# A change to a kernel

A Trainium2 kernel in raw Bass. Each change is traced through the code before it is run; then its result is given, and at the end why.

## The inputs

From the reference program:

~~~python
D_MODEL = 1024
BATCH = 1
SEQ = 512
DEPTH = 1
DEC_BATCH = 1
DEC_SEQ = 32
PAST_LEN = 512
CHUNK = 64
D_LRU = 1024
LRU_BLOCKS = 16
LRU_BW = D_LRU // LRU_BLOCKS
LRU_C = 8.0
CONV_W = 4
M_HEADS = 4
M_HD = 256
D_M = M_HEADS * M_HD
CONV_CH = D_LRU + 2 * D_M
IN_COLS = CONV_CH + 2 * D_M + 2 * M_HEADS + 2 * D_MODEL
N_GROUPS = 4
EXP_PER_GROUP = 4
N_EXPERTS = N_GROUPS * EXP_PER_GROUP
TOP_K_IN_GROUP = 2
D_EXPERT = 512
EPS = 1e-6
kernel_name = "hawk_mlstm_hmoe_streaming_step"
~~~

The reference program's inputs, by name, type and shape:

~~~text
x_prompt: float32 [1, 512, 1024]
x_sample: float32 [1, 32, 1024]
state_conv: float32 [1, 1, 3, 3072]
state_lru: float32 [1, 1, 1024]
state_mlstm_C: float32 [1, 1, 4, 256, 256]
state_mlstm_n: float32 [1, 1, 4, 256]
state_mlstm_m: float32 [1, 1, 4]
g_mix: float32 [1, 1024]
w_in: float32 [1, 1024, 7176]
b_igate: float32 [1, 4]
b_fgate: float32 [1, 4]
conv_w: float32 [1, 4, 3072]
conv_b: float32 [1, 3072]
lru_wr: float32 [1, 16, 64, 64]
lru_br: float32 [1, 1024]
lru_wi: float32 [1, 16, 64, 64]
lru_bi: float32 [1, 1024]
lru_lambda: float32 [1, 1024]
m_gn: float32 [1, 1024]
w_pa: float32 [1, 1024, 1024]
w_pb: float32 [1, 1024, 1024]
w_out: float32 [1, 1024, 1024]
g_ffn: float32 [1, 1024]
w_group: float32 [1, 1024, 4]
b_group: float32 [1, 4]
w_erouter: float32 [1, 4, 1024, 4]
b_erouter: float32 [1, 4, 4]
w_gate: float32 [1, 16, 1024, 512]
w_up: float32 [1, 16, 1024, 512]
w_down: float32 [1, 16, 512, 1024]
g_final: float32 [1024]
~~~

## The kernel

This version passes the check below. Parts that the changes do not touch are left out, as marked.

~~~python
from contextlib import ExitStack, contextmanager
import concourse.bass as bass
from concourse import mybir
P = 128
F32 = mybir.dt.float32
F32R = mybir.dt.float32r
BF16 = mybir.dt.bfloat16
I32 = mybir.dt.int32
U32 = mybir.dt.uint32
ALU = mybir.AluOpType
ACT = mybir.ActivationFunctionType
AX = mybir.AxisListType
ds = bass.ds
class Steps:
    def __init__(self, eng, sem):
        self.eng, self.sem, self.base, self.n = eng, sem, 0, 0
    def do(self, ins):
        self.n += 1
        ins.then_inc(self.sem, 1)
    def wait(self):
        self.eng.wait_ge(self.sem, self.base + self.n)
    def link(self, ins):
        self.do(ins)
        self.wait()
    @contextmanager
    def loop(self, count, per, start=0):
        base = self.base + self.n
        with self.eng.Fori(start, start + count) as i:
            self.base, self.n = i * per + (base - start * per), 0
            yield i
        assert self.n == per, f"{self.n} steps in the body, not {per}"
        self.base, self.n = base + count * per, 0
# ... lines 33 to 37 left out
):
    D = x_prompt.shape[2]
    LP, LS = x_prompt.shape[1], x_sample.shape[1]
    N = LP + LS
    HB = N // 2
    KT = D // P
    JP = LP // P
    J = JP + 1
# ... lines 46 to 54 left out
    NG, EG = w_erouter.shape[1], w_erouter.shape[3]
    NE, F = w_gate.shape[1], w_gate.shape[3]
    FT = F // P
    NR = NG + NG * EG
# ... lines 59 to 65 stand in the diff
    win = w_in[0].rearrange("(k p) n -> p k n", p=P)
    wpa = w_pa[0].rearrange("(k p) n -> p k n", p=P)
    wpb = w_pb[0].rearrange("(k p) n -> p k n", p=P)
    wout = w_out[0].rearrange("(k p) n -> p k n", p=P)
# ... lines 70 to 84 left out
    with ExitStack() as ctx:
        def sem(name):
            return ctx.enter_context(nc.semaphore(name))
        def dram(name, shape, dt):
# ... lines 89 to 95 stand in the diff
        def cut(name, n):
            cuts[name] = size[0]
            size[0] += -(-n // 8) * 8
        for name, n in (
            ("xh", KT * N), ("xl", KT * N), ("xpad", P - LS), ("w", RS * 2 * KT * P),
# ... lines 101 to 107 left out
            ("small", 96), ("sig", 2 * N), ("counts", NE + EXTRA + 2 + P),
        ):
            cut(name, n)
        base = -(-nc.sbuf_base // 32) * 32
        rounded = ctx.enter_context(nc.sbuf_tensor("MEM_R", [P, size[0]], F32R))
        plain = nc.alloc_sbuf_tensor_at("MEM", [P, size[0]], F32, offset=base)
        def source(tensor, name, *dims, plus=0):
# ... lines 115 to 117 left out
            v = nc.alloc_sbuf_tensor_at(tensor, [P, n], F32, offset=base + 4 * (cuts[name] + plus))[:, :]
            return v if len(dims) == 1 else v.rearrange("p (a b) -> p a b", a=dims[0])
        def at(name, *dims, plus=0, mem=plain):
# ... lines 121 to 123 left out
            v = mem[:, cuts[name] + plus:cuts[name] + plus + n]
# ... lines 125 to 138 left out
        xh, xl = parts("xh", KT, N)
        xflat = [at("xh", KT * N + P - LS, plus=m * KT * N, mem=rounded) for m in range(2)]
# ... lines 141 to 143 left out
        assert cuts["en"] == cuts["mb"] + H * N
# ... lines 145 to 173 left out
        row = {n: at("tmp", N, plus=m * N)[0:H] for m, n in enumerate(["i", "lf", "b"])}
        f_rows, f_abs = (at("tmp", N, plus=m * N)[32:32 + H] for m in range(2))
        row |= {n: at("og", N, plus=m * N)[0:H] for m, n in enumerate(["g", "M"])}
        row |= {n: at("v", N, plus=m * N)[0:H] for m, n in enumerate(["mt", "t1"])}
        row |= {n: at("rs", N, plus=m * N)[0:H] for m, n in enumerate(["wk", "ex"])}
        inter_row = at("nout", LS)[0:H]
        mout = at("small", 2, plus=0)[0:H]
        b_i, m0 = (at("small", 1, plus=2 + m)[0:H] for m in range(2))
        b_f = at("small", 1, plus=4)[32:32 + H]
        eps = at("small", 1, plus=6)
        warm = at("small", 1, plus=64)
        ssq = at("small", J, plus=8)
        rstd = at("small", J, plus=14)
        newt = at("small", J, plus=48)
        cl = at("small", KT, plus=20)
        ltmp = at("small", KT, plus=28)
        neg_last = at("small", 2, plus=36)[0:H]
        x_junk = at("en", D)
        x2_junk = at("rs", D // 2)
        zeros = at("my", D, plus=(KT - 2) * N)
# ... lines 194 to 205 left out
        assert cuts["qs"] + KT * 2 * LS <= cuts["ident"]
        late0 = 4 * KT * N - 2 * H * N
        sig2 = [at("sig", N, plus=m * N) for m in range(2)]
        mrg_in = [source(f"MERGED{m}", "q", N, plus=late0 + m * N) for m in range(2)]
        assert cuts["q"] + late0 + 2 * N <= cuts["ident"]
        x2 = at("xh", J, D)
        gffn = at("xh", D, plus=J * D)
        gfin = at("xh", D, plus=J * D + D)
        wr = at("xh", KT, NR, plus=J * D + 2 * D)
        brt = at("xh", NR, plus=J * D + 2 * D + KT * NR)
        CH = MC * F
        raw_at = [cuts["mb"] + c * CH for c in range(6)]
        split_at = [cuts["w"] + c * 2 * CH for c in range(4)] + [raw_at[5] + CH + m * 2 * CH for m in range(2)]
        rows_at, tail_at = split_at[3] + 2 * CH - cuts["w"], split_at[5] + 2 * CH - cuts["w"]
        assert cuts["w"] + rows_at + 2 * KT * P + F <= raw_at[0] and cuts["w"] + tail_at + F <= cuts["ident"]
        chunk_dims = [(MC, F)] * 4 + [(FT // 2, D)] * 2
        moe_hl = [parts("w", *dims, plus=a - cuts["w"]) for a, dims in zip(split_at, chunk_dims)]
        moe_raw = [source(f"CHUNK{c}", "w", *dims, plus=raw_at[c] - cuts["w"]) for c, dims in enumerate(chunk_dims)]
        at0 = split_at[4] - cuts["q"]
        def late(plus, *dims, mem=plain):
            return at("q", *dims, plus=at0 + plus, mem=mem)
        assert cuts["q"] + at0 + J * D + 2 * D + 2 * N <= cuts["ident"]
        T = late(0, J, D)
        tT = late(J * D, 2, D)
        o = [J * D + 2 * D + KT * NR + NR]
        def small(*dims):
            n = 1
            for d in dims:
                n *= d
            got = at("xh", *dims, plus=o[0])
            o[0] += n
            assert o[0] <= cuts["w"] - cuts["xh"], o[0]
# ... lines 238 to 244 stand in the diff
        A12, tp12 = small(2, J, NE), small(2, J, NE)
        ne, ext, xex, xin = small(NE), small(NE), small(NE), small(NE)
        ssqp, half_ms = small(J, 2), small(J)
        tot = small(1)
        ioe = small(EXTRA)
        cmp8 = small(EXTRA, NE)
        te = small(TAB)
        tok_in, tok_first = small(J), small(J)
        io_tab, io_rank = at("counts", TAB), at("counts", P, plus=TAB)
        NX = TAB - NE
        bf_words = nc.alloc_sbuf_tensor_at("AT", [P, 2 * 2 * N], BF16, offset=base + 4 * (cuts["q"] + at0 + J * D + 2 * D))
        at_rank = [bf_words[:, m * J * P:(m + 1) * J * P].rearrange("p (j n) -> p j n", j=J) for m in range(2)]
        bf0 = 2 * J * P
        at_tile = bf_words[:, bf0:bf0 + 4 * J * NE].rearrange("p (m j n) -> p m j n", m=2, j=J)
        at_extra = bf_words[:, bf0:bf0 + 4 * J * NX].rearrange("p (m j n) -> p m j n", m=2, j=J)
        bf0 += 4 * J * NE
        ones_b, tri_b = bf_words[:, bf0:bf0 + P], bf_words[:, bf0 + P:bf0 + 2 * P]
# ... lines 262 to 274 stand in the diff
        hid = at("w", F, plus=rows_at + 2 * KT * P)
        sg = at("w", F, plus=tail_at)
        hidT = parts("xh", FT, P, plus=J * D)
        yt = at("sig", D)
        idcur = at("small", 2, plus=60).bitcast(U32)
        assert cuts["v1"] + D <= cuts["cols"] and cuts["sig"] + D <= cuts["counts"]
        ya, yb = at("w", J, D), at("w", J, D, plus=J * D)
        last_hl = [parts("w", FT // 2, D, plus=a - cuts["w"]) for a in split_at[0:2]]
# ... lines 283 to 285 left out
        assert 4 * D <= 2 * CH and 2 * N <= CH
        fin = x2
        PJ = ctx.enter_context(nc.psum_tensor("PJ", [P, 4, 512], F32))
        MS = ctx.enter_context(nc.psum_tensor("MS", [P, 2, 512], F32))
        NM = ctx.enter_context(nc.psum_tensor("NM", [P, 2, 512], F32))
# ... lines 291 to 295 left out
        small_out, rows_zeroed, waits_passed = sem("small_out"), sem("rows_zeroed"), sem("waits_passed")
        ms_full, ms_free, pj_full, pj_free = sem("ms_full"), sem("ms_free"), sem("pj_full"), sem("pj_free")
        nm_full, nm_free = sem("nm_full"), sem("nm_free")
        steps_v, steps_a, steps_p = sem("steps_v"), sem("steps_a"), sem("steps_p")
# ... lines 300 to 319 left out
        choices_ready, cum_done, places_ready, slots_done, route_ready = (
            sem(n) for n in ("choices_ready", "cum_done", "places_ready", "slots_done", "route_ready"))
        chunk_in, chunk_hi, chunk_lo, chunk_used = (
            [sem(f"chunk_{what}{c}") for c in range(6)] for what in ("in", "hi", "lo", "used"))
        xg_in, xT_full, xT_hi, xgT_ready = sem("xg_in"), sem("xT_full"), sem("xT_hi"), sem("xgT_ready")
# ... lines 325 to 331 stand in the diff
            sem(n) for n in ("sum_ready", "sum_squares", "fin_root", "fin_out"))
        fin_ready = [sem(f"fin_ready{j}") for j in range(J)]
        rows_of = [P] * JP + [LS]
        CONSTS, LATE_CONSTS = [0], [0]
        NCONST, NLATE = 12, 13
        ORDER = [JP] + list(range(JP))
        HALF = D // 2
# ... lines 339 to 345 left out
        def tok(j):
            return slice(P * j, P * j + rows_of[j])
        def part_a(hd):
            return PJ_A0 if isinstance(hd, int) and hd == 0 else hd * PJ_HEAD + (PJ_LOOP - PJ_HEAD)
# ... lines 350 to 363 left out
        def out_bank(j):
            return PJ[0:rows_of[j], j, :] if j < JP else NM[0:rows_of[j], 1, :]
        out_low = NM[LS:2 * LS, 1, :]
        def await_step(eng, semaphore, value):
            eng.wait_ge(semaphore, value)
            eng.sem_inc(waits_passed, 1)
        def three_passes(pe, out, w, x, first, last):
            for n, (a, b) in enumerate(THREE):
# ... lines 372 to 375 left out
        def _(sp):
            def group(cols, w_slot):
                sp.dma_start(raw[w_slot], win[:, :, cols]).then_inc(raw_in[w_slot], 16)
            for j in range(J):
                src = x_prompt[0, tok(j), :] if j < JP else x_sample[0]
                sp.dma_start(x_in[0:rows_of[j], j, :], src).then_inc(x_in_landed[j], 16)
# ... lines 382 to 398 left out
            def load_group(hd, g, wait=True):
                if wait:
                    await_step(sp, pj_full, group_used(hd, g - RS) if g >= RS else group_used(hd - 1, g - RS + NGR))
                group(ds(GROUPS[g] + hd * CT * P, P), g % RS)
            def load_gates(hd):
                for m, w in enumerate((lru_wr, lru_wi)):
# ... lines 405 to 412 left out
            def store_state(hd, evicted=14):
                await_step(sp, ms_free, hd * MS_HEAD + (MS_PRE + 2 + evicted))
                for m, (dC, dn) in enumerate(((p_C, p_n), (s_C, s_n))):
# ... lines 416 to 418 left out
                load_group(0, g, wait=False)
            sp.wait_ge(consts, NCONST)
            load_gates(0)
            load_state(0)
# ... lines 423 to 429 stand in the diff
                load_group(0, g)
            for g in range(RS - 2):
                load_group(1, g)
            def head_loads(hd, ahead):
                for g in range(RS - 2, NGR):
                    load_group(hd, g)
                    if g == RS - 1:
                        await_step(sp, pj_full, hd * PJ_HEAD + (PJ_B0 - PJ_HEAD + 10))
# ... lines 438 to 461 left out
            def mix_loads(n):
                for m in (1, 2, 3):
                    await_step(sp, mix_full, n * 4 + (m - 3))
                    load_mix(n, m)
            for m in (1, 2, 3):
                await_step(sp, mix_full, m + 1 + (m == 3))
# ... lines 468 to 470 left out
            with sp.Fori(2, NCT2 - 1) as n:
                mix_loads(n)
                await_step(sp, mix_full, n * 4 + 1)
# ... lines 474 to 501 left out
            def loads(cs, tile, e):
                for c in cs:
                    await_step(sp, chunk_lo[c], tile)
# ... lines 505 to 510 left out
            last = sp.value_load(last_i[0:1, 0:1], min_val=NE - 1, max_val=TILES - 1)
            with sp.Fori(2, TILES) as i:
                with sp.If(i + 1 < last):
                    e_next = sp.value_load(te_i[0:1, ds(i + 1, 1)], min_val=0, max_val=NE - 1)
# ... lines 515 to 518 left out
            for j in ORDER:
                sp.wait_ge(fin_ready[j], 1)
                dst = y_prompt[0, P * j:P * (j + 1), :] if j < JP else y_sample[0]
                sp.dma_start(dst, fin[0:rows_of[j], j, :]).then_inc(fin_out, 16)
            sp.wait_ge(fin_out, 16 * J)
        @block.gpsimd
        def _(pool):
# ... lines 526 to 544 left out
            const(pool.affine_select(out=tri, in_=ones, compare_op=ALU.is_gt, fill=0.0, base=0,
                                     pattern=[[1, P]], channel_multiplier=-1))
            const(pool.affine_select(out=sel, in_=sel, compare_op=ALU.is_equal, fill=0.0, base=0,
                                     pattern=[[1, H], [0, P]], channel_multiplier=-1))
            def low(w, slot):
                await_step(pool, hi_done, w + 1)
                hi, lo = hl[slot]
                tt(lo, raw[slot], hi.bitcast(F32), ALU.subtract).then_inc(lo_done, 1)
            def low_group(hd, g):
                low(hd * NGR + (1 + g), g % RS)
            def masks(hd):
                for j in range(J):
                    await_step(pool, dexp_ready, hd * J + (j + 1))
                    d = dp[:, j, P * j:P * j + P] if j < JP else dp[0:LS, j, 0:LS]
                    pool.affine_select(out=d, in_=d, compare_op=ALU.is_ge, fill=0.0, base=0,
                                       pattern=[[1, rows_of[j]]], channel_multiplier=-1).then_inc(masked, 1)
            pool.wait_ge(rows_scanned, 1)
            for m, dst in enumerate((p_m, s_m)):
# ... lines 563 to 574 left out
            for m, half in enumerate(halves):
                pool.wait_ge(branch_hi, 1 + m)
                tt(branch[0][1][:, half], lru_y[:, half], branch[0][0][:, half].bitcast(F32), ALU.subtract).then_inc(branch_split[0], 1)
# ... lines 578 to 585 left out
            def count(out, pattern, mult=0):
                late_const(pool.iota(out, pattern=pattern, base=0, channel_multiplier=mult, allow_small_or_imprecise_dtypes=True))
            pool.wait_ge(mix_full, 4 * NCT2)
            count(io4, [[0, J], [1, NG]])
            count(ioe, [[1, EXTRA]])
            count(te, [[1, TAB]])
            count(tok_in, [[0, J]], 1)
            count(tok_first, [[P, J]])
            count(io_tab, [[1, TAB]])
# ... lines 595 to 600 left out
            for x in (tok_in, tok_first):
                late_const(pool.affine_select(out=x, in_=x, compare_op=ALU.is_ge, fill=0.0, base=N - 1,
# ... lines 603 to 611 left out
            for u, j in enumerate(ORDER):
                pool.wait_ge(t_ready, u + 1)
                pool.dma_start(t_dram[tok(j), :], T[0:rows_of[j], j, :]).then_inc(t_out, 16)
            def gather_rows(index):
                pool.indirect_dma_start(out=xg, out_offset=None, in_=t_dram,
                                        in_offset=bass.IndirectOffsetOnAxis(ap=index, axis=0)).then_inc(xg_in, 16)
            def gather(col):
                pool.tensor_copy(idcur[:, 0:1], ids[:, ds(col, 1)]).then_inc(steps_p, 1)
                await_step(pool, steps_p, col - 1)
# ... lines 621 to 623 left out
            gather_rows(ids[:, 0:1])
            pool.wait_ge(xT_full, 1)
            gather_rows(ids[:, 1:2])
            def stage(i):
# ... lines 628 to 649 stand in the diff
                    n = rows_of[j]
                    if m:
                        pool.wait_ge(ya_in[j], 16)
                    pool.indirect_dma_start(out=x2[0:n, j, :], out_offset=None, in_=y_dram,
                                            in_offset=bass.IndirectOffsetOnAxis(ap=slot_i[0:n, m, j:j + 1], axis=0),
# ... lines 655 to 657 left out
        def _(act):
# ... lines 659 to 663 left out
            for batch in X_BATCHES:
                for j in batch:
                    n = rows_of[j]
                    act.wait_ge(x_in_landed[j], 16)
                    st.link(act.activation(x_junk[0:n], x_in[0:n, j, :], ACT.Square, accum_out=ssq[0:n, j:j + 1]))
# ... lines 669 to 676 left out
            for j in range(J):
                n = rows_of[j]
                for half in range(2):
                    u = 2 * j + half
                    act.wait_ge(ms_full, u + 1)
                    act.copy(xh[:, 4 * half:4 * half + 4, tok(j)], MS[:, half, :].rearrange("p (m n) -> p m n", m=4)[:, :, 0:n])\
# ... lines 683 to 689 left out
            st.link(act.activation(ltmp, lam, ACT.Abs))
            st.link(act.activation(ltmp, ltmp, ACT.Exp, scale=-1.0))
# ... lines 692 to 695 left out
            gates_of = PJ[:, 2:4, 0:HB]
# ... lines 697 to 699 left out
            st.link(act.activation(f_abs, f_rows, ACT.Abs))
            st.link(act.activation(f_abs, f_abs, ACT.Exp, scale=-1.0))
# ... lines 702 to 707 left out
            def pj(u):
                return PJ[:, 2 * (u % 2):2 * (u % 2) + 2, :]
# ... lines 710 to 728 left out
            def squares(hd):
                act.wait_ge(nm_full, hd + 1)
                act.wait_ge(ms_free, hd * MS_HEAD + (MS_PRE + 2 + 11))
                act.activation(sq[:, :, 0:LP], NM[:, :, 0:LP], ACT.Square)
# ... lines 733 to 736 left out
            def second_part(hd, inputs=(4, 5)):
# ... lines 738 to 745 left out
                if isinstance(hd, int) and hd == 0:
# ... lines 747 to 752 left out
                    act.sem_inc(ms_free, 2)
# ... lines 754 to 757 left out
                def gates(c):
                    for m, name in enumerate(("br", "bi")):
# ... lines 760 to 792 left out
            for m, src in enumerate((row["M"], row["ex"])):
# ... lines 794 to 807 left out
            with act.Fori(1, H) as hd:
# ... lines 809 to 814 left out
                weights_exp(hd)
                to_conv(hd, 3)
                high_group(hd, 7)
                sigmoid_qk(hd, 2)
# ... lines 819 to 825 stand in the diff
            def gate(n, m):
                high_mix(n, m + 3)
                act.wait_ge(mix_full, n * 4 + (m + 1))
                if not (isinstance(n, int) and n == 0):
# ... lines 830 to 838 left out
            for m, kts in enumerate(by_head):
# ... lines 840 to 852 left out
            def x2_square(u, half):
                j, cols = ORDER[u], slice(half * HALF, (half + 1) * HALF)
                n = rows_of[j]
# ... lines 856 to 859 left out
            def turned_x2(u, half):
                n = rows_of[ORDER[u]]
# ... lines 862 to 866 left out
            def finish_x2(u):
                j = ORDER[u]
                n = rows_of[j]
# ... lines 870 to 884 left out
            def high_chunk(c, i):
                act.wait_ge(chunk_in[c], i * 16 + 16)
                if not (isinstance(i, int) and i == 0):
# ... lines 888 to 893 left out
                act.wait_ge(xT_full, n)
                act.copy(xgT[0].rearrange("p k n -> p (k n)"), MS.rearrange("p a n -> p (a n)")).then_inc(xT_hi, 1)
            def result(i):
                act.wait_ge(chunk_used[5], i)
# ... lines 898 to 904 stand in the diff
                act.activation(sg, PJ[:, 0, :], ACT.Sigmoid).then_inc(sg_ready, 1)
            def turned_hidden(i):
# ... lines 907 to 913 stand in the diff
            act.activation(dv, dv, ACT.Exp).then_inc(routing_exps, 1)
            act.activation(warm, eps, ACT.Sigmoid)
            high_chunk(0, 1)
            gate(0)
# ... lines 918 to 926 left out
            def stage(i):
                high_chunk(0, i + 1)
                gate(i)
                high_chunk(1, i + 1)
                high_chunk(2, i + 1)
# ... lines 932 to 944 stand in the diff
                    stage(i)
            gate(last)
            for c in (4, 5):
                act.wait_ge(chunk_in[c], last * 16 + 16)
                await_step(act, chunk_used[c - 4], last + 1)
                act.copy(last_hl[c - 4][0], moe_raw[c]).then_inc(chunk_hi[c], 1)
            act.wait_ge(hT_full, last + 1)
            act.copy(last_hT[0].rearrange("p f n -> p (f n)"), NM[:, 0, :]).then_inc(hT_hi, 1)
            act.activation(warm, eps, ACT.Sqrt)
            for c in range(2):
                await_step(act, chunk_lo[c], last + 1)
            act.wait_ge(chunk_used[5], last)
            act.activation(y_hl[0][0], PJ[:, 2:4, :].rearrange("p a n -> p (a n)"), ACT.Copy,
                           scale=slot_w[:, ds(last - 1, 1)]).then_inc(y_hi, 1)
            for half in range(2):
                act.wait_ge(last_full, half + 1)
                act.activation(y_hl[1][0][:, 512 * half:512 * half + 512], PJ[:, half, :], ACT.Copy,
                               scale=slot_w[:, ds(last, 1)]).then_inc(y_hi, 1)
            for group in FIN_SETS:
                for u in group:
                    j = ORDER[u]
                    n = rows_of[j]
# ... lines 967 to 972 left out
        def _(pe):
# ... lines 974 to 979 left out
            def pj(u):
                return PJ[:, 2 * (u % 2):2 * (u % 2) + 2, :]
            pe.wait_ge(gmix_in, 16)
            for half in range(2):
                spread = pe.matmul(NM[:, half, :], ones[0:1, :], gm_row[:, half * HALF:(half + 1) * HALF], start=True, stop=True)
            spread.then_inc(gmix_spread, 1)
            for j in range(J):
                n = rows_of[j]
# ... lines 988 to 1004 left out
            def project(hd, g):
# ... lines 1006 to 1008 left out
                columns(b, g % RS, hd * NGR + (1 + g), (xh, xl), pj_full)
# ... lines 1010 to 1022 left out
            columns(pj(1), RS - 1, 0, (xh, xl), pj_full)
            def second_part(hd):
# ... lines 1025 to 1027 left out
                if isinstance(hd, int) and hd == 0:
                    gate_columns()
                await_step(pe, bd_in, hd * 64 + 64)
# ... lines 1031 to 1158 left out
            def out_pass(u, kt, half):
                j, c = ORDER[u], half * 4 + kt // 2
                cols = slice((kt % 2) * HALF, (kt % 2 + 1) * HALF)
                if j == JP:
                    hi, lo = (hl[out_slot(c)][a].rearrange("p k n -> p (k n)")[:, cols] for a in range(2))
                    if kt == 0:
                        pe.matmul(NM[0:2 * LS, 1, :], merged_s[:, kt, :], hi, start=True, stop=False)
                    ins = pe.matmul(out_bank(j), merged_s[:, kt, 0:LS], lo, start=False, stop=False)
                    if kt:
                        ins = pe.matmul(NM[0:2 * LS, 1, :], merged_s[:, kt, :], hi, start=False, stop=kt == KT - 1)
# ... lines 1169 to 1172 left out
            for kt in range(KT):
                pe.wait_ge(merged_split, kt + 2)
                pe.wait_ge(lo_done, W_OUT + kt // 2 + 1)
                for u in range(J):
                    if kt == 0 and u:
                        pe.wait_ge(mul_done, 2 * (NCT2 - 1) + 1 + (ORDER[u] >= 2))
# ... lines 1179 to 1185 left out
            pe.matmul(NM[:, 0, 0:J * NR], ident, lg.rearrange("p j n -> p (j n)"), start=True, stop=False)
            def turn_x2(u, half):
                j = ORDER[u]
                n = rows_of[j]
# ... lines 1190 to 1196 left out
            def logits(u, half):
                j = ORDER[u]
                n = rows_of[j]
                pe.wait_ge(tT_ready[half], u + 1)
                for kt in range(4 * half, 4 * half + 4):
                    last = pe.matmul(NM[0:n, 0, j * NR:(j + 1) * NR], tT[:, u % 2, kt * P:kt * P + n], wr[:, kt, :],
# ... lines 1203 to 1222 left out
            b = NM[:, 1, 0:(J + 1) * NE]
            pe.matmul(b, tri_b, AA.rearrange("p j e -> p (j e)"), start=True, stop=False)
            for j in range(J):
                n = rows_of[j]
                last = pe.matmul(b[:, (j + 1) * NE:(J + 1) * NE].rearrange("p (j e) -> p j e", e=NE), ones_b[0:n, :],
                                 AA[0:n, j, :].unsqueeze(1).to_broadcast([n, J - j, NE]), start=False, stop=j == J - 1)
            last.then_inc(cum_done, 1)
            for m in range(2):
                pe.wait_ge(places_ready, m + 1)
                for j in range(J):
                    n = rows_of[j]
                    last = pe.matmul(NM[:, 0, 128:128 + 2 * NE], at_rank[m][0:n, j, :], at_tile[0:n, m, j, :],
                                     start=m + j == 0, stop=m == 1 and j == J - 1)
            last.then_inc(slots_done, 1)
            def extra_slots():
                pe.wait_ge(places_ready, 3)
# ... lines 1239 to 1245 stand in the diff
                await_step(pe, xg_in, n * 16)
                for half in range(2):
                    for m in range(4):
                        last = pe.transpose(MS[:, half, P * m:P * m + P], xg[:, (4 * half + m) * P:(4 * half + m + 1) * P], ident)
# ... lines 1250 to 1252 left out
            def gate_up(i):
                pe.wait_ge(xgT_ready, i + 1)
                for c in range(4):
                    pe.wait_ge(chunk_lo[c], i + 1)
                    for m in range(MC):
                        kt = (c % 2) * MC + m
                        last = three_passes(pe, PJ[:, c // 2, :], lambda a: xgT[a][:, kt, :], lambda a: moe_hl[c][a][:, m, :],
# ... lines 1260 to 1267 stand in the diff
                    for half in range(2):
                        for m in range(FT // 2):
                            f = (c % 2) * (FT // 2) + m
                            last = three_passes(pe, PJ[:, 2 + half, :], lambda a: hidT[a][:, f, :],
                                                lambda a: moe_hl[c][a][:, m, half * 512:(half + 1) * 512], f == 0, f == FT - 1)
                    last.then_inc(chunk_used[c], 1)
            def turn_hidden(i):
                pe.wait_ge(hid_ready, i + 1)
                for f in range(FT):
                    last = pe.transpose(NM[:, 0, f * P:(f + 1) * P], hid[:, f * P:(f + 1) * P], ident)
                last.then_inc(hT_full, 1)
            gate_up(0)
            turn_rows(2)
# ... lines 1281 to 1286 stand in the diff
            turn_hidden(1)
            last = pe.value_load(last_i[0:1, 0:1], min_val=NE - 1, max_val=TILES - 1)
            with pe.Fori(2, TILES) as i:
                with pe.If(i < last):
# ... lines 1291 to 1299 left out
            for half in range(2):
                for c in (4, 5):
                    await_step(pe, chunk_lo[c], last + 1)
                    for m in range(FT // 2):
                        f = (c % 2) * (FT // 2) + m
                        done = three_passes(pe, PJ[:, half, :], lambda a: last_hT[a][:, f, :],
                                            lambda a: last_hl[c - 4][a][:, m, half * 512:(half + 1) * 512], f == 0, f == FT - 1)
                done.then_inc(last_full, 1)
            sums = MS, NM, PJ[:, 2:4], PJ[:, 0:2], MS
            def pick_rows(t, u):
                j = ORDER[u]
                n = rows_of[j]
# ... lines 1312 to 1329 left out
        def _(dve):
            st = Steps(dve, steps_v)
            tt, ts, stt = dve.tensor_tensor, dve.tensor_scalar, dve.scalar_tensor_tensor
            dve.sem_inc(ms_free, 2)
            dve.sem_inc(pj_free, 3)
            dve.sem_inc(pj_full, 1)
            dve.sem_inc(nm_free, 1)
            dve.sem_inc(conv_done, 2)
            dve.sem_inc(silu_done, 2)
            dve.sem_inc(head_out, 64)
            dve.sem_inc(merged_split, 1)
# ... lines 1341 to 1343 left out
            def refine(steps, rows, cols):
                r, s, m = rstd[rows, cols], newt[rows, cols], ssq[rows, cols]
                steps.link(dve.reciprocal(r, r))
                steps.link(ts(m, m, 1.0 / D, EPS, ALU.mult, ALU.add))
                steps.link(tt(s, r, r, ALU.mult))
                steps.link(tt(s, s, m, ALU.mult))
                steps.link(ts(s, s, -0.5, 1.5, ALU.mult, ALU.add))
                steps.link(tt(r, r, s, ALU.mult))
            def normalise(j):
                n = rows_of[j]
                x = x_in[0:n, j, :].rearrange("p (a n) -> p a n", a=2)
                stt(x, x, rstd[0:n, j:j + 1], NM[0:n, :, :], ALU.mult, ALU.mult).then_inc(xn_ready, 1)
            def rest_of_x(j):
                n = rows_of[j]
                for half in range(2):
                    dve.wait_ge(xh_ready, 2 * j + half + 1)
                    x = MS[:, half, :].rearrange("p (m n) -> p m n", m=4)[:, :, 0:n]
                    tt(xl[:, 4 * half:4 * half + 4, tok(j)], x, xh[:, 4 * half:4 * half + 4, tok(j)].bitcast(F32), ALU.subtract)\
                        .then_inc(x_split, 1)
                    dve.wait_ge(x_split, 2 * j + half + 1)
                    dve.sem_inc(ms_free, 1)
# ... lines 1365 to 1384 left out
            dve.sem_inc(v_turned, 1)
            dve.wait_ge(hi_done, 1)
            tt(hl[RS - 1][1], raw[RS - 1], hl[RS - 1][0].bitcast(F32), ALU.subtract).then_inc(lo_done, 1)
# ... lines 1388 to 1390 left out
            for g in range(3):
                dve.wait_ge(hi_done, 2 + g)
                tt(hl[g][1], raw[g], hl[g][0].bitcast(F32), ALU.subtract).then_inc(lo_done, 1)
# ... lines 1394 to 1415 left out
            def low(w, slot):
                await_step(dve, hi_done, w + 1)
                tt(hl[slot][1], raw[slot], hl[slot][0].bitcast(F32), ALU.subtract).then_inc(lo_done, 1)
            def distances(hd):
                for j in range(J):
                    n = rows_of[j]
                    d, m = (dp[:, j, P * j:LP], slice(P * j, LP)) if j < JP else (dp[0:n, j, 0:LS], slice(LP, N))
                    ts(d, line(Mb[0:n, ds(hd, 1), m]), gcol[0:n, j, ds(hd, 1)], 0.0, ALU.subtract, ALU.max).then_inc(dist_ready, 1)
                for c in range(CT):
                    st.do(ts(n0rep[:, c, :], ones, v2t[:, ds(hd * CT + (V2C["n0"] + c), 1)], None, ALU.mult))
            def conv(hd, t):
# ... lines 1427 to 1438 left out
                for tap in range(1, TAPS):
                    ins = stt(dst, buf[:, tap:tap + LN_], cw[tap], dst, ALU.mult, ALU.add)
                    st.link(ins) if tap < TAPS - 1 else ins.then_inc(conv_done, 1)
            def silu(hd, s):
# ... lines 1443 to 1446 left out
                else:
                    stt(x, x, float(HD) ** -0.5, bsig[:, s % 2, :], ALU.mult, ALU.mult).then_inc(silu_done, 1)
            def lru(hd, c):
# ... lines 1450 to 1452 left out
                stt(r, r, 1.0, tmp[:, 3, :], ALU.add, ALU.mult).then_inc(poly_ready, 1)
# ... lines 1454 to 1583 left out
            def gated(n, m, products):
# ... lines 1585 to 1588 left out
                tt(dst, PJ[:, 2 * m:2 * m + 2, 0:HB], xv, ALU.mult).then_inc(mul_done, 1)
            dve.wait_ge(my_done, H)
            gated(0, 0, 3)
            for m, kts in enumerate(by_head):
                dve.wait_ge(branch_hi, 3 + m)
                tt(branch[1][1][:, kts], m_y[:, kts], branch[1][0][:, kts].bitcast(F32), ALU.subtract).then_inc(branch_split[1], 1)
            dve.wait_ge(head_out, 64 * H + 64)
            gated(0, 1, 5)
            def merge(n):
# ... lines 1598 to 1606 left out
                dve.sem_inc(merged_split, 1)
# ... lines 1608 to 1618 left out
            dve.sem_inc(ms_free, 1)
            dve.wait_ge(late_in, 16 * (5 + NG))
            tt(wr, wr, gffc.unsqueeze(2).to_broadcast([P, KT, NR]), ALU.mult).then_inc(gw_ready, 1)
# ... lines 1622 to 1643 left out
            for u in range(J):
                j = ORDER[u]
                n = rows_of[j]
# ... lines 1647 to 1654 left out
                st.link(dve.reciprocal(r_, r_))
                st.link(tt(s_, r_, r_, ALU.mult))
                st.link(tt(s_, s_, m_, ALU.mult))
                st.link(ts(s_, s_, -0.5, 1.5, ALU.mult, ALU.add))
# ... lines 1659 to 1663 left out
            def low_chunk(c, i):
                dve.wait_ge(chunk_hi[c], i + 1)
                tt(moe_hl[c][1], moe_raw[c], moe_hl[c][0].bitcast(F32), ALU.subtract).then_inc(chunk_lo[c], 1)
            st.wait()
            L = st.link
            def spread(x, n):
                return x.unsqueeze(2).to_broadcast([P, J, n])
            def first_max(x, best, onehot, index):
                L(dve.tensor_reduce(best, x, AX.X, ALU.max))
                L(tt(onehot, x, spread(best, NG), ALU.is_lt))
                L(stt(onehot, onehot, 64.0, io4, ALU.mult, ALU.add))
                L(dve.tensor_reduce(index, onehot, AX.X, ALU.min))
                L(tt(onehot, io4, spread(index, NG), ALU.is_equal))
            gl = lg[:, :, 0:NG]
            first_max(gl, gmax, ohg, gidx)
            eg = lg[:, :, NG:NR].rearrange("p j (g e) -> p j g e", g=NG)
            L(tt(chosen, eg, ohg.unsqueeze(3).to_broadcast([P, J, NG, EG]), ALU.mult))
            L(dve.tensor_reduce(es, chosen.rearrange("p j g e -> p j e g"), AX.X, ALU.add))
            for m in range(2):
                first_max(es, v12[:, m, :], ohe[:, m], i12[:, m, :])
                if m == 0:
                    L(stt(es, ohe[:, 0], -3.0e38, es, ALU.mult, ALU.add))
            for m in range(2):
                st.do(tt(A12[:, m].rearrange("p j (g e) -> p j g e", g=NG), ohg.unsqueeze(3).to_broadcast([P, J, NG, EG]),
                         ohe[:, m].unsqueeze(2).to_broadcast([P, J, NG, EG]), ALU.mult))
            st.wait()
            tt(AA[:, 0:J, :], A12[:, 0], A12[:, 1], ALU.add).then_inc(choices_ready, 1)
            def spread2(x, n):
                return x.unsqueeze(3).to_broadcast([P, 2, J, n])
            def token(x, n):
                return x.unsqueeze(1).unsqueeze(3).to_broadcast([P, 2, J, n])
            for m, x in enumerate((tok_in, tok_first)):
                st.do(tt(at_tile[:, :, :, m * NE:(m + 1) * NE], A12, token(x, NE), ALU.mult))
            ior = io_rank.unsqueeze(1).to_broadcast([P, J, P])
            dve.wait_ge(cum_done, 1)
            cum = NM[:, 1, 0:J * NE].rearrange("p (j e) -> p j e", j=J).unsqueeze(1).to_broadcast([P, 2, J, NE])
            L(tt(tp12, cum, A12, ALU.mult))
            L(dve.tensor_reduce(r12, tp12, AX.X, ALU.add))
            for m in range(2):
                tt(at_rank[m], ior, spread(r12[:, m, :], P), ALU.is_equal).then_inc(places_ready, 1)
            st.do(dve.tensor_copy(ne, NM[:, 1, J * NE:(J + 1) * NE]))
            st.do(tt(t4, gl, spread(gmax, NG), ALU.subtract))
            tt(dv, v12[:, 1, :], v12[:, 0, :], ALU.subtract).then_inc(gaps_ready, 1)
            dve.wait_ge(slots_done, 1)
            L(dve.tensor_copy(tp12[:, 0, 0, :], NM[:, 0, 128 + NE:128 + 2 * NE]))
            L(tt(ids[:, 0:NE], NM[:, 0, 128:128 + NE], tp12[:, 0, 0, :], ALU.add))
            dve.sem_inc(route_ready, 1)
            def extra_tiles():
                L(ts(ext, ne, float(P) + 0.5, None, ALU.is_gt))
                for m in range(2, J):
                    L(stt(ext, ne, float(P * m) + 0.5, ext, ALU.is_gt, ALU.add))
                L(dve.tensor_tensor_scan(xin, ones[:, 0:NE], ext, 0.0, ALU.mult, ALU.add))
                st.do(ts(tot, xin[:, NE - 1:NE], float(NE - 1), None, ALU.add))
                L(tt(xex, xin, ext, ALU.subtract))
                st.do(dve.tensor_copy(last_i, tot))
                st.do(stt(e12, gidx.unsqueeze(1).to_broadcast([P, 2, J]), float(EG), i12, ALU.mult, ALU.add))
                st.do(ts(q12, r12, float(P) - 0.5, None, ALU.is_gt))
                L(tt(tp12, A12, xex.unsqueeze(1).unsqueeze(1).to_broadcast([P, 2, J, NE]), ALU.mult))
                L(dve.tensor_reduce(x12, tp12, AX.X, ALU.add))
                for n in range(2, J):
                    L(stt(q12, r12, float(P * n) - 0.5, q12, ALU.is_gt, ALU.add))
                st.do(stt(r12, q12, -float(P), r12, ALU.mult, ALU.add))
                st.do(ts(a12, q12, 0.5, None, ALU.is_gt))
                L(stt(t12, x12, float(NE - 1), q12, ALU.add, ALU.add))
                L(tt(t12, t12, e12, ALU.subtract))
# ... lines 1729 to 1754 stand in the diff
                L(tt(ids[:, NE:TAB], PJ[:, 2, 0:NX], tp12[:, 0, 0, 0:NX], ALU.add))
                dve.sem_inc(extra_ready, 1)
            def choice_weights():
                dve.wait_ge(routing_exps, 2)
                L(dve.tensor_reduce(pg, t4, AX.X, ALU.add))
                L(dve.reciprocal(pg, pg))
                L(ts(w1, dv, 1.0, None, ALU.add))
                L(dve.reciprocal(w1, w1))
                L(tt(w1, w1, pg, ALU.mult))
                tt(w2, w1, dv, ALU.mult).then_inc(weights_ready, 1)
            def rest_of_rows(n):
                dve.wait_ge(xT_hi, n)
                tt(line(xgT[1]), line(MS), line(xgT[0]).bitcast(F32), ALU.subtract).then_inc(xgT_ready, 1)
            def gate(i):
                dve.wait_ge(sg_ready, i + 1)
                tt(sg, PJ[:, 0, :], sg, ALU.mult).then_inc(gs_ready, 1)
            def hidden(i):
                dve.wait_ge(gs_ready, i + 1)
                dve.wait_ge(chunk_used[3], i + 1)
                tt(hid, PJ[:, 1, :], sg, ALU.mult).then_inc(hid_ready, 1)
            def rest_of_hidden(i):
                dve.wait_ge(hT_hi, i + 1)
                tt(line(hidT[1]), NM[:, 0, :], line(hidT[0]).bitcast(F32), ALU.subtract).then_inc(hidT_ready, 1)
# ... lines 1778 to 1782 left out
            low_chunk(3, 0)
            choice_weights()
            gate(0)
            low_chunk(0, 1)
# ... lines 1787 to 1793 stand in the diff
            low_chunk(3, 1)
# ... lines 1795 to 1800 stand in the diff
                low_chunk(1, i + 1)
                low_chunk(2, i + 1)
                hidden(i)
                rest_of_rows(i + 2)
# ... lines 1805 to 1810 left out
            last = dve.value_load(last_i[0:1, 0:1], min_val=NE - 1, max_val=TILES - 1)
# ... lines 1812 to 1814 left out
            def low_last(c):
                dve.wait_ge(chunk_hi[c], last + 1)
                tt(last_hl[c - 4][1], moe_raw[c], last_hl[c - 4][0].bitcast(F32), ALU.subtract).then_inc(chunk_lo[c], 1)
# ... lines 1818 to 1822 left out
            tt(line(last_hT[1]), NM[:, 0, :], line(last_hT[0]).bitcast(F32), ALU.subtract).then_inc(hidT_ready, 1)
# ... lines 1824 to 1827 left out
            for t in range(2):
                for j in range(J):
                    ins = ts(pick[:, t, tok(j)], io_rank[:, 0:rows_of[j]], sel_id[:, t:t + 1], -float(P * j), ALU.subtract, ALU.is_equal)
                    fv.do(ins)
            fv.wait()
            dve.sem_inc(pick_operands, 1)
            def rest_of_y(t, out, cols):
# ... lines 1835 to 1841 stand in the diff
            sums = MS, NM, PJ[:, 2:4], PJ[:, 0:2], MS
            def add_rows(u):
                j = ORDER[u]
                n = rows_of[j]
# ... lines 1846 to 1849 left out
            def finish(g):
                dve.wait_ge(fin_root, g + 1)
                refine(fv, slice(0, P), slice(FIN_SETS[g][0], FIN_SETS[g][-1] + 1))
                for u in FIN_SETS[g]:
                    j = ORDER[u]
                    n = rows_of[j]
                    stt(fin[0:n, j, :], fin[0:n, j, :], rstd[0:n, u:u + 1], gfin[0:n], ALU.mult, ALU.mult).then_inc(fin_ready[j], 1)
# ... lines 1857 to 1867 left out
def kernel(**inputs):
# ... lines 1869 to 1878 left out
    for i, shape in enumerate(_OUTS):
# ... lines 1880 to 1883 left out
~~~

## The check

Each version is built for the chip and then run in the instruction-level simulator with its race detector on. The run must end, and the outputs must be finite and agree with the reference within bounds. A version can fail by a data race, a semaphore race, a deadlock, NaN or inf, wrong values, a read of memory that it has not written, or a refusal by the build. The simulator fills memory that was never written with NaN and refuses most reads of bytes that still belong to an earlier tile.

## Change 1, to the kernel above

~~~diff
--- before.py
+++ after.py
@@ -59,7 +59,6 @@
     EXTRA = (2 * N) // P
     TILES = NE + EXTRA
     TAB = TILES + 2
-    WT = 32
     EPS = 1e-6
     LRU_C = 8.0
     assert HB * 2 == N and HB <= 512 and CT == 2 and EG == NG
@@ -89,7 +88,6 @@
             return nc.dram_tensor(name, shape, dt, kind="Internal").ap()
         t_dram = dram("t_rows", [N, D], F32)
         y_dram = dram("expert_rows", [TILES * P + 1, D], F32)
-        w_dram = dram("slot_weights", [P * WT, 1], F32)
         rows_dram = dram("gate_rows", [2 * H * N + H * LS], F32)
         size = [0]
         cuts = {}
@@ -238,7 +236,9 @@
             return got
         gffc = v2t[:, V2C["gffn"]:V2C["gffn"] + KT]
         lg, chosen = small(J, NR), small(J, NG, EG)
-        gmax, gidx, pg, w1, w2, dv = (small(J) for _ in range(6))
+        gmax, gidx, pg, dv = (small(J) for _ in range(4))
+        w12 = small(2, J)
+        w1, w2 = w12[:, 0], w12[:, 1]
         v12, i12, e12, r12, x12, q12, t12, a12 = (small(2, J) for _ in range(8))
         t4, ohg, io4, es = small(J, NG), small(J, NG), small(J, NG), small(J, EG)
         ohe = small(2, J, EG)
@@ -262,13 +262,20 @@
         bf0 += 2 * P
         AA = bf_words[:, bf0:bf0 + (J + 1) * NE].rearrange("p (j n) -> p j n", j=J + 1)
         assert bf0 + (J + 1) * NE <= 2 * 2 * N and NX <= NE
-        is_extra = late(J * D, 2, J, NX)
         slot_i = small(2, J).bitcast(U32)
         te_i = small(TAB).bitcast(I32)
         last_i = small(1).bitcast(I32)
-        w_at = small(2, J).bitcast(U32)
-        slot_w = small(WT)
+        slot_w = small(TAB)
         sel_id = small(2)
+        is_tile = small(2, J, TAB)
+        w_left = small(2, J)
+        small(-o[0] % 8)
+        w_third = nc.alloc_sbuf_tensor_at("W3", [P, 6 * J], BF16, offset=base + 4 * (cuts["xh"] + o[0])).rearrange("p (k m j) -> p k m j", k=3, m=2)
+        small(3 * J)
+        s_words = nc.alloc_sbuf_tensor_at("SB", [P, 4 * N], BF16, offset=base + 4 * cuts["sig"])
+        at_place = s_words[:, 0:2 * J * P].rearrange("p (m j n) -> p m j n", m=2, j=J)
+        at_weight = s_words[:, 2 * J * P:2 * J * (P + 3 * TAB)].rearrange("p (m j k t) -> p m j k t", m=2, j=J, k=3)
+        assert 2 * J * (P + 3 * TAB) <= 4 * N
         ids = small(TAB).bitcast(U32)
         xg = at("v1", D)
         xgT = parts("w", KT, P, plus=rows_at)
@@ -325,7 +332,7 @@
         sg_ready, gs_ready, hid_ready, hT_full, hT_hi, hidT_ready = (
             sem(n) for n in ("sg_ready", "gs_ready", "hid_ready", "hT_full", "hT_hi", "hidT_ready"))
         y_ready, y_out, last_full = sem("y_ready"), sem("y_out"), sem("last_full")
-        weights_ready, w_moved = sem("weights_ready"), sem("w_moved")
+        weights_ready, w_split = sem("weights_ready"), sem("w_split")
         y_hi, pick_operands = sem("y_hi"), sem("pick_operands")
         ya_in = [sem(f"ya_in{j}") for j in range(J)]
         sum_ready, sum_squares, fin_root, fin_out = (
@@ -423,7 +430,6 @@
             for m in range(NE - 2, TILES):
                 sp.dma_start(y_dram[m * P:(m + 1) * P, :], zeros).then_inc(rows_zeroed, 16)
             sp.dma_start(y_dram[TILES * P:TILES * P + 1, :], zeros[0:1]).then_inc(rows_zeroed, 16)
-            sp.dma_start(w_dram.rearrange("(p t) a -> p (t a)", p=P), zeros[:, 0:WT]).then_inc(rows_zeroed, 16)
             sp.wait_ge(pj_full, PJ_A0)
             load_group(0, RS - 1, wait=False)
             for g in range(RS, NGR):
@@ -628,22 +634,22 @@
                 await_step(pool, xT_full, i + 2)
                 gather(i + 2)
             stage(0)
-            pool.wait_ge(rows_zeroed, 16 * (EXTRA + 4))
+            pool.wait_ge(weights_ready, 1)
+            st.link(pool.tensor_copy(w_third[:, 0], w12))
+            st.link(tt(w_left, w12, w_third[:, 0], ALU.subtract))
+            st.link(pool.tensor_copy(w_third[:, 1], w_left))
+            st.link(tt(w_left, w_left, w_third[:, 1], ALU.subtract))
+            st.link(pool.tensor_copy(w_third[:, 2], w_left))
             pool.wait_ge(weights_ready, 2)
-            for j in ORDER:
-                n = rows_of[j]
-                for m, w in enumerate((w1, w2)):
-                    pool.indirect_dma_start(out=w_dram, out_offset=bass.IndirectOffsetOnAxis(ap=w_at[0:n, m, j:j + 1], axis=0),
-                                            in_=w[0:n, j:j + 1], in_offset=None).then_inc(w_moved, 16)
+            for k in range(3):
+                tt(at_weight[:, :, :, k, :], is_tile, w_third[:, k].unsqueeze(3).to_broadcast([P, 2, J, TAB]), ALU.mult).then_inc(w_split, 1)
             stage(1)
-            pool.wait_ge(w_moved, 16 * 2 * J)
-            pool.dma_start(slot_w, w_dram.rearrange("(p t) a -> p (t a)", p=P)).then_inc(w_moved, 16)
             pool.wait_ge(extra_ready, 1)
             last = pool.value_load(last_i[0:1, 0:1], min_val=NE - 1, max_val=TILES - 1)
             with pool.Fori(2, TILES) as i:
                 with pool.If(i < last):
                     stage(i)
-            pool.wait_ge(weights_ready, 3)
+            pool.wait_ge(weights_ready, 4)
             await_step(pool, y_out, last * 16)
             for m in range(2):
                 for j in ORDER:
@@ -819,7 +825,7 @@
                 head_root(hd - 1)
                 to_conv(hd, 4)
                 sigmoid_qk(hd, 3)
-                act.wait_ge(rows_zeroed, 16 * (EXTRA + 4))
+                act.wait_ge(rows_zeroed, 16 * (EXTRA + 3))
                 second_part(hd, (5,))
             def high_mix(n, m):
                 high(m % 4, mix_landed(n + m // 4, m % 4))
@@ -898,7 +904,7 @@
                 await_step(act, y_out, i * 16)
                 act.activation(yt, PJ[:, 2:4, :].rearrange("p a n -> p (a n)"), ACT.Copy,
                                scale=slot_w[:, ds(i - 1, 1)]).then_inc(y_ready, 1)
-                act.wait_ge(y_ready, i + 1)
+                act.wait_ge(y_ready, i)
                 act.dma_start(y_dram[ds(i * P - P, P), :], yt).then_inc(y_out, 16)
             def gate(i):
                 act.wait_ge(chunk_used[1], i + 1)
@@ -907,7 +913,6 @@
                 act.wait_ge(hT_full, i + 1)
                 act.copy(hidT[0].rearrange("p f n -> p (f n)"), NM[:, 0, :]).then_inc(hT_hi, 1)
             act.sem_inc(y_out, 16)
-            act.sem_inc(y_ready, 1)
             turned_rows(1)
             act.wait_ge(gaps_ready, 1)
             act.activation(t4, t4, ACT.Exp).then_inc(routing_exps, 1)
@@ -932,13 +937,12 @@
                 turned_rows(i + 2)
                 high_chunk(3, i + 1)
                 high_chunk(4, i)
-                if not isinstance(i, int):
-                    result(i)
+                if isinstance(i, int):
+                    act.wait_ge(weights_ready, 3)
+                result(i)
                 turned_hidden(i)
                 high_chunk(5, i)
             stage(1)
-            act.wait_ge(w_moved, 16 * (2 * J + 1))
-            result(1)
             last = act.value_load(last_i[0:1, 0:1], min_val=NE - 1, max_val=TILES - 1)
             with act.Fori(2, TILES) as i:
                 with act.If(i < last):
@@ -1239,7 +1243,15 @@
                 for m in range(2):
                     for j in range(J):
                         n = rows_of[j]
-                        last = pe.matmul(PJ[:, 2, 0:2 * NX], at_rank[m][0:n, j, :], at_extra[0:n, m, j, :],
+                        last = pe.matmul(PJ[:, 2, 0:2 * NX], at_place[0:n, m, j, :], at_extra[0:n, m, j, :],
+                                         start=m + j == 0, stop=m == 1 and j == J - 1)
+                last.then_inc(slots_done, 1)
+            def slot_weights():
+                pe.wait_ge(w_split, 3)
+                for m in range(2):
+                    for j in range(J):
+                        n = rows_of[j]
+                        last = pe.matmul(NM[:, 1, 0:3 * TAB], at_place[0:n, m, j, :], at_weight[0:n, m, j].rearrange("p k t -> p (k t)"),
                                          start=m + j == 0, stop=m == 1 and j == J - 1)
                 last.then_inc(slots_done, 1)
             def turn_rows(n):
@@ -1260,8 +1272,6 @@
                                             kt == 0, kt == KT - 1)
                     last.then_inc(chunk_used[c], 1)
             def down(i, chunks=(4, 5)):
-                if not isinstance(i, int):
-                    await_step(pe, y_ready, i)
                 pe.wait_ge(hidT_ready, i)
                 for c in chunks:
                     pe.wait_ge(chunk_lo[c], i)
@@ -1281,6 +1291,7 @@
             turn_hidden(0)
             extra_slots()
             gate_up(1)
+            slot_weights()
             turn_rows(3)
             pe.wait_ge(extra_ready, 1)
             down(1)
@@ -1729,26 +1740,27 @@
                 L(tt(t12, t12, a12, ALU.mult))
                 L(tt(t12, t12, e12, ALU.add))
             def extra_places():
-                iox = io_tab[:, NE:TAB].unsqueeze(1).unsqueeze(1).to_broadcast([P, 2, J, NX])
+                iox = io_tab.unsqueeze(1).unsqueeze(1).to_broadcast([P, 2, J, TAB])
                 st.do(tt(cmp8, xin.unsqueeze(1).to_broadcast([P, EXTRA, NE]), ioe.unsqueeze(2).to_broadcast([P, EXTRA, NE]), ALU.is_le))
-                L(tt(is_extra, iox, spread2(t12, NX), ALU.is_equal))
+                L(tt(is_tile, iox, spread2(t12, TAB), ALU.is_equal))
+                dve.sem_inc(weights_ready, 1)
                 st.do(dve.tensor_reduce(te[:, NE:TILES], cmp8, AX.X, ALU.add))
                 for m in range(2):
-                    st.do(tt(at_rank[m], ior, spread(r12[:, m, :], P), ALU.is_equal))
-                    st.do(tt(at_extra[:, :, :, m * NX:(m + 1) * NX], is_extra, token((tok_in, tok_first)[m], NX), ALU.mult))
+                    st.do(tt(at_place[:, m], ior, spread(r12[:, m, :], P), ALU.is_equal))
+                    st.do(tt(at_extra[:, :, :, m * NX:(m + 1) * NX], is_tile[:, :, :, NE:TAB], token((tok_in, tok_first)[m], NX), ALU.mult))
                 st.wait()
                 dve.sem_inc(places_ready, 1)
                 L(ts(te, te, float(NE - 1), None, ALU.min))
                 st.do(dve.tensor_copy(te_i, te))
-            def weight_places():
-                L(stt(x12, r12, float(WT), t12, ALU.mult, ALU.add))
-                dve.tensor_copy(w_at, x12).then_inc(weights_ready, 1)
             def base_places():
                 L(stt(a12, t12, float(P), r12, ALU.mult, ALU.add))
                 L(ts(q12, t12, tot, -1.5, ALU.subtract, ALU.is_lt))
                 L(stt(a12, a12, -float(TILES * P), q12, ALU.add, ALU.mult))
                 L(ts(a12, a12, float(TILES * P), None, ALU.add))
                 dve.tensor_copy(slot_i, a12).then_inc(weights_ready, 1)
+            def place_weights():
+                dve.wait_ge(slots_done, 3)
+                dve.tensor_reduce(slot_w, NM[:, 1, 0:3 * TAB].rearrange("p (k t) -> p t k", k=3), AX.X, ALU.add).then_inc(weights_ready, 1)
             def extra_rows():
                 dve.wait_ge(slots_done, 2)
                 L(dve.tensor_copy(tp12[:, 0, 0, 0:NX], PJ[:, 2, NX:2 * NX]))
@@ -1787,7 +1799,6 @@
             extra_places()
             hidden(0)
             rest_of_rows(2)
-            weight_places()
             low_chunk(1, 1)
             low_chunk(2, 1)
             extra_rows()
@@ -1795,6 +1806,7 @@
             rest_of_hidden(0)
             low_chunk(4, 0)
             low_chunk(5, 0)
+            place_weights()
             def stage(i):
                 low_chunk(0, i + 1)
                 gate(i)
@@ -1835,7 +1847,6 @@
                 tt_in = PJ[:, 2:4, :].rearrange("p a n -> p (a n)") if t == 0 else PJ[:, cols.start // 512, :]
                 stt(y_hl[t][1][:, cols], tt_in, slot_w[:, ds(last + (t - 1), 1)], y_hl[t][0][:, cols].bitcast(F32),
                     ALU.mult, ALU.subtract).then_inc(pick_operands, 1)
-            dve.wait_ge(w_moved, 16 * (2 * J + 1))
             for n, (t, cols) in enumerate(((0, slice(0, D)), (1, slice(0, HALF)), (1, slice(HALF, D)))):
                 dve.wait_ge(y_hi, n + 1)
                 rest_of_y(t, n, cols)
~~~

### Trace

1. The diff in order, with N=544, J=5, NE=16, EXTRA=8, TILES=24, TAB=26, NX=10.
   - `WT` and `w_dram` are removed.
   - `w1`, `w2` become halves of `w12`. New smalls: `is_tile`, `w_left`, BF16 `w_third`; `slot_w` shrinks from 32 to 26.
   - `at_place` and `at_weight` are laid over "sig". `w_split` replaces `w_moved`.
   - SP drops one zeroing DMA; ACT's count becomes EXTRA+3.
   - Pool splits the weights into three BF16 parts and multiplies them by `is_tile`; the scatter and its waits go.
   - ACT: the `y_ready` threshold drops by one, and `result(1)` moves into `stage(1)` behind `weights_ready` 3.
   - PE: `extra_slots` reads `at_place`; `slot_weights` writes `NM[:, 1, 0:78]`; `down` loses its `y_ready` wait.
   - DVE: `is_tile` spans all tiles, `weight_places` goes, `place_weights` comes.

2. Space in the xh region. `o` starts at 5120+2048+160+20 = 7348 words. Printed smalls up to `last_i` add 1019. Then `slot_w` 26, `sel_id` 2, `is_tile` 260 and `w_left` 10 reach 8665. `small(-o[0] % 8)` adds 7, giving 8672. `small(3 * J)` gives 8687 and `ids` 8713. The limit is `cuts["w"]` = 4352+4352+96 = 8800. The margin is 87 words, 348 bytes, and the assert in `small` holds. `w_third` needs 30 BF16 = 15 words, exactly what is reserved, at a 32-byte multiple. `.rearrange` straight on a tensor handle already occurs in `MS.rearrange(...)`.

3. Space in "sig": 10*(128+78) = 2060 BF16 against 4*544 = 2176, so the assert passes. `yt = at("sig", D)` covers the same bytes. Can ACT write `yt` over live operands? `result(1)` follows `act.wait_ge(weights_ready, 3)`. The third increment belongs to `place_weights`, which waits `slots_done` 3. That increment sits on the last `slot_weights` matmul, and the Trainium skill says matmuls complete in program order, so `extra_slots` is covered too. The overlap closes.

4. `weights_ready` values. `choice_weights` gives 1, the `sem_inc` after `is_tile` gives 2, `place_weights` 3, `base_places` 4. The call of `base_places` is left out. In the base, Pool waited for 2 after `weight_places` and 3 before using `slot_i`, so `base_places` comes after `weight_places`. No call is printed from `extra_places` down to the new `place_weights()`, which leaves the later omitted lines. Pool's new wait for 4 fits. All increments come from DVE in order, and the 2 follows a linked `is_tile`.

5. The removed `await_step(pe, y_ready, i)`: can `down(i)` overwrite `PJ[:, 2:4]` while ACT reads it? `down(2)` waits `hidT_ready` 2, from `rest_of_hidden(1)`, which waits `hT_hi` 2, from `turned_hidden(1)`. In ACT's stage, `result(1)` stands before `turned_hidden(1)`, and `act.wait_ge(y_ready, i)` holds ACT until its activation has completed. For i=10 the chain is the same: `result(9)`, `turned_hidden(9)`, `hidT_ready` 10, `down(10)`. That chain replaces the wait. `y_ready` starts at 0 and `result(1)` raises it to 1, so threshold i is exact. `y_out` starts at 16; results 1..last-1 bring it to 16*last, as Pool awaits.

6. Deadlock around `stage(1)`? ACT needs `weights_ready` 3, hence `slot_weights`, hence `w_split` 3 from Pool, hence `weights_ready` 2 from `extra_places`. PE runs `gate_up(1)` first, needing `chunk_lo` 2 for chunks 0..3; DVE issues those four before `place_weights`. PE's `down(1)` needs `hidT_ready` 1 and `chunk_lo` 4, 5 at 1, also ahead of `place_weights`. `turn_rows(3)` needs `xg_in` 48, gathered in Pool's `stage(0)`. No cycle appears.

7. PSUM bank 1 of NM. Its earlier contents are `cum` and the counts; DVE's reads of them precede the `st.wait()` and the third `places_ready`, which PE awaits in `extra_slots`. ACT and DVE meanwhile use `NM[:, 0]`, a different bank. The first matmul has `start` true over 128 output partitions, the rest accumulate, and DVE reads after `slots_done` 3. Operands are both BF16 and the output is 78 fp32 columns. This closes.

8. Values. `at_place` is the one-hot of `r12` after the subtraction of 128 per extra tile, and `is_tile` compares 0..25 with `t12`. The product places each weight at [rank, tile]. Three BF16 remainders carry 24 bits, and a one-hot sum adds only zeros. Unused slots get 0, as the zeroed DRAM gave. Rows 32..127 of the sample tile are excluded by `[0:n]`.

9. Pool legality: `tt(at_weight[:, :, :, k, :], ...)` touches SBUF only, and its three free dimensions are of a kind already used on DVE. The skill warns that consecutive Pool instructions are no barrier between cores; each of the five steps is linked, and every core works its own partitions. `w12` is complete at `weights_ready` 1.

10. Which semaphore does Pool's `st` drive? Its definition is left out, and no added line defines it. Were it `steps_p`, `gather(2)` would leave 1, the links would raise it to 6, and `gather(3)`'s wait for 2 would pass early, letting the DMA read `idcur` unordered. In the base, `await_step(pool, steps_p, col - 1)` counts only gather copies, so an `st` already used before them cannot share it. The printed lines do not settle this; it remains the main doubt.

11. Removed waits. Pool's `rows_zeroed` wait: eleven DMAs now (10+1) make 16*(8+3), ACT waits for that, and `y_out` carries it to Pool. DVE's final `w_moved` wait: DVE writes `slot_w` itself, and ACT's later signals follow its `weights_ready` 3 wait.

12. Weighing: no printed line shows a fault. The riskiest new access is `yt` over `at_place`, closed by `act.wait_ge(weights_ready, 3)`. The unseen `st` in Pool is the remaining risk, and it would show as a race or a refused build. The forecast is a pass.

Verdict before the run: it passes the check (chance of passing: 66 in 100).

### Result

The version failed with a data race.

~~~text
RaceCondition: Single-core race (core 0)
READ(W3_66) without proper synchronization with prior op WRITE(W3_66) which is Pool instruction #140, but this READ is only synchronized with Pool instructions through #138.
Prior Instruction I-857 :  PL TensorCopy wait:S[weights_ready]>=1 out=[dt.bfloat16@W3_66_set:[[30, 128], [1, 10]]] in=[dt.float32@MEM_49_set+7548:[[52704, 128], [1, 10]]]  update:S[steps_p]++1
Current Instruction I-859 :  PL TensorTensor wait:S[steps_p]>=1 out=[dt.float32@MEM_49_set+8655:[[52704, 128], [1, 10]]] in=[dt.float32@MEM_49_set+7548:[[52704, 128], [1, 10]], dt.bfloat16@W3_66_set:[[30, 128], [1, 10]]] op=AluOpType.subtract  update:S[steps_p]++1
~~~

## Trying a fix

Step 10 named this fault: I-857 updates `steps_p`, and I-859 waits for only 1, the count `gather(2)` already gave. Hence Pool #140 is uncovered. A repair needs a separate count; `w_split` serves, with PE's threshold raised by five, and leaves `gather(3)` its own count.

~~~diff
--- before.py
+++ after.py
@@ -636,9 +636,10 @@
             stage(0)
             pool.wait_ge(weights_ready, 1)
-            st.link(pool.tensor_copy(w_third[:, 0], w12))
-            st.link(tt(w_left, w12, w_third[:, 0], ALU.subtract))
-            st.link(pool.tensor_copy(w_third[:, 1], w_left))
-            st.link(tt(w_left, w_left, w_third[:, 1], ALU.subtract))
-            st.link(pool.tensor_copy(w_third[:, 2], w_left))
+            split = Steps(pool, w_split)
+            split.link(pool.tensor_copy(w_third[:, 0], w12))
+            split.link(tt(w_left, w12, w_third[:, 0], ALU.subtract))
+            split.link(pool.tensor_copy(w_third[:, 1], w_left))
+            split.link(tt(w_left, w_left, w_third[:, 1], ALU.subtract))
+            split.link(pool.tensor_copy(w_third[:, 2], w_left))
             pool.wait_ge(weights_ready, 2)
             for k in range(3):
@@ -1248,5 +1249,5 @@
                 last.then_inc(slots_done, 1)
             def slot_weights():
-                pe.wait_ge(w_split, 3)
+                pe.wait_ge(w_split, 8)
                 for m in range(2):
                     for j in range(J):
~~~

The five links count 1 to 5 on `w_split`, which nothing else raises before them, so each wait covers its own producer. The three products make it 8, the new PE threshold. `steps_p` again counts gather copies alone. No space or semaphore is added. The remaining risk is a second fault behind the first, most likely around `at_weight` over "sig" or in the left-out lines; the printed orderings there hold, so a pass is likely. Chance of passing: 82 in 100.

The patched version passed the check.

The run confirms that the five links on `w_split` and PE's threshold of 8 pass together; neither hunk was run alone, and the patched version was not run on a chip. The patch cures the fault. PE still waits for the same three products, so the whole change stays. A separate count is not the only repair: `st` could have counted the copy of `gather(2)`, with the later gathers' waits raised by five. `gather(3)` gets its exact count back by the code; no message reports on it. No other printed place needs mending.

## Why change 1 failed

The rule comes from the code: `Steps.link` waits for `self.base + self.n`, a count of that object's own increments, so it holds only if every other increment of its semaphore is ordered after that wait or after the increments that the wait counts. `gather` raises `steps_p` directly with `.then_inc(steps_p, 1)`. Before the change the printed gather copies had that count to themselves, which made `col - 1` exact. All five new links were one short.

On a chip (not run) the reported pair is unclear: both instructions use the same partitions, so the same cores, while the Trainium skill's warning about consecutive Pool instructions concerns different cores. The miscount also opens `gather(3)`: `steps_p` is at least 5, its wait is 2, and the wait no longer covers the `idcur` copy. Whether that does harm there is open, and part of `gather` is not printed.

The trace in hindsight. Step 10 came close, asking which semaphore drives Pool's `st` and computing 1, then 6. It looked only at `gather(3)` and missed that 1 already satisfies the first new link. It then reasoned that "an `st` already used before them cannot share it"; the case to test was an `st` not used before, with its count at 0.

`steps_v, steps_a, steps_p = sem("steps_v"), sem("steps_a"), sem("steps_p")` beside `st = Steps(dve, steps_v)` points to `steps_p`, and `await_step(pool, steps_p, col - 1)` requires that only gathers raise it before.

Step 9's "each of the five steps is linked" is true of the code, but no link's wait covers its own step, so the protection that step 9 takes from it is missing, and step 12's pass falls with it.

Step 2's count agrees with the message: `w_left`, ten words that end at 8665, starts at 8655.

To carry over. When a change adds steps through a counting helper, list every increment of the helper's semaphore that bypasses the helper, and compute the value that the semaphore can reach at each wait without the step that the wait must cover. A direct `then_inc` that can land before the helper's own increments leaves the helper's waits too low, and the added steps make the direct user's later waits too low as well.
